# A change to a kernel

A Trainium2 kernel in raw Bass. Each change is traced through the code before it is run; then its result is given, and at the end why.

## The inputs

From the reference program:

~~~python
D_MODEL = 1024
BATCH = 1
SEQ = 512
DEPTH = 1
DEC_BATCH = 8
DEC_SEQ = 1
PAST_LEN = 4096
PAGE_SIZE = 128
D_CONV = D_MODEL
CONV_K = 31
GLA_HEADS = 4
GLA_DK = D_MODEL // 2
GLA_DV = D_MODEL
GLA_HK = GLA_DK // GLA_HEADS
GLA_HV = GLA_DV // GLA_HEADS
GLA_RANK = 16
GLA_TAU = 16.0
GLA_CHUNK = 64
D_FF = ((8 * D_MODEL // 3 + 255) // 256) * 256
N_ADA = 9
EPS = 1e-6
IN_SPLITS = (D_CONV, D_CONV, GLA_DK, GLA_DK, GLA_DV, GLA_DV, GLA_RANK, D_MODEL, D_MODEL)
N_IN = sum(IN_SPLITS)
kernel_name = 'hybrid_conformer_gla_decoder_step'
_drawn_inputs = setup_inputs
def setup_inputs(seed: int = 0) -> dict:
    key = jax.random.key(seed)
    ks = jax.random.split(key, 40)
    def nrm(k, shape, scale):
        return jax.random.normal(k, shape, dtype=jnp.float32) * scale
    def gain(k, shape):
        return 1.0 + nrm(k, shape, 0.02)
    L = DEPTH
    return {
        'x_prompt': nrm(ks[0], (BATCH, SEQ, D_MODEL), 1.0),
        'x_sample': nrm(ks[1], (DEC_BATCH, DEC_SEQ, D_MODEL), 1.0),
        'c_prompt': nrm(ks[2], (BATCH, D_MODEL), 1.0),
        'c_sample': nrm(ks[3], (DEC_BATCH, D_MODEL), 1.0),
        'state_conv': nrm(ks[4], (L, DEC_BATCH, CONV_K - 1, D_CONV), 0.5),
        'state_gla': nrm(ks[5], (L, DEC_BATCH, GLA_HEADS, GLA_HK, GLA_HV), 0.5),
        'w_ada': nrm(ks[6], (L, D_MODEL, N_ADA * D_MODEL), 0.5 * D_MODEL ** -0.5),
        'b_ada': nrm(ks[7], (L, N_ADA * D_MODEL), 0.01),
        'norm_ffn1': gain(ks[8], (L, D_MODEL)),
        'ffn1_gate': nrm(ks[9], (L, D_MODEL, D_FF), D_MODEL ** -0.5),
        'ffn1_up': nrm(ks[10], (L, D_MODEL, D_FF), D_MODEL ** -0.5),
        'ffn1_down': nrm(ks[11], (L, D_FF, D_MODEL), D_FF ** -0.5),
        'norm_mix': gain(ks[12], (L, D_MODEL)),
        'w_in': nrm(ks[13], (L, D_MODEL, N_IN), D_MODEL ** -0.5),
        'conv_w': nrm(ks[14], (L, CONV_K, D_CONV), CONV_K ** -0.5),
        'conv_b': nrm(ks[15], (L, D_CONV), 0.02),
        'conv_ln_g': gain(ks[16], (L, D_CONV)),
        'conv_ln_b': nrm(ks[17], (L, D_CONV), 0.02),
        'w_conv_out': nrm(ks[18], (L, D_CONV, D_MODEL), D_CONV ** -0.5),
        'w_alpha': nrm(ks[19], (L, GLA_RANK, GLA_DK), GLA_RANK ** -0.5),
        'b_alpha': nrm(ks[20], (L, GLA_DK), 0.1),
        'gla_norm': gain(ks[21], (L, GLA_DV)),
        'w_gla_out': nrm(ks[22], (L, GLA_DV, D_MODEL), GLA_DV ** -0.5),
        'w_out': nrm(ks[23], (L, D_MODEL, D_MODEL), D_MODEL ** -0.5),
        'norm_ffn2': gain(ks[24], (L, D_MODEL)),
        'ffn2_gate': nrm(ks[25], (L, D_MODEL, D_FF), D_MODEL ** -0.5),
        'ffn2_up': nrm(ks[26], (L, D_MODEL, D_FF), D_MODEL ** -0.5),
        'ffn2_down': nrm(ks[27], (L, D_FF, D_MODEL), D_FF ** -0.5),
        'norm_final': gain(ks[28], (D_MODEL,)),
        'w_ada_final': nrm(ks[29], (D_MODEL, 2 * D_MODEL), 0.5 * D_MODEL ** -0.5),
        'b_ada_final': nrm(ks[30], (2 * D_MODEL,), 0.01),
    }
def setup_inputs(seed=0):
    import zlib
    import numpy as np
    out = dict(_drawn_inputs(seed))
    spreads = {}
    factors = {'norm_ffn1': 8.0,
     'conv_b': 8.0,
     'conv_ln_g': 64.0,
     'conv_ln_b': 64.0,
     'gla_norm': 64.0,
     'norm_ffn2': 22.698,
     'norm_final': 7.582,
     'b_ada_final': 4.214}
    for name, (base, spread) in spreads.items():
        noise = np.random.default_rng([zlib.crc32(name.encode()), seed]).standard_normal(out[name].shape)
        drawn = base * np.exp(spread * noise) if base else spread * noise
        out[name] = __import__('jax').numpy.asarray(drawn.astype(out[name].dtype))
    for name, factor in factors.items():
        out[name] = (out[name] * factor).astype(out[name].dtype)
    return out
~~~

## The kernel

This version passes the check below. Parts that the changes do not touch are left out, as marked.

~~~python
from contextlib import ExitStack
import numpy as np
import concourse.bass as bass
from concourse import mybir
F32 = mybir.dt.float32
F32R = mybir.dt.float32r
BF16 = mybir.dt.bfloat16
U16 = mybir.dt.uint16
ALU = mybir.AluOpType
ACT = mybir.ActivationFunctionType
AX_X = mybir.AxisListType.X
P = 128
D = 1024
KT = D // P
NP = 512
NS = 8
N = NP + NS
HALF = N // 2
FF = 2816
TAPS = 31
# ... lines 21 to 32 left out
VECS = ["norm_ffn1", "norm_mix", "norm_ffn2", "norm_final", "conv_b", "conv_ln_g", "conv_ln_b",
        "gla_norm", "b_alpha"]
VROW = {name: 8 * j for j, name in enumerate(VECS)}
NVEC = 8 * 8 + 4
TAPS_AT = [1, 2, 1, 1, 2, 0, 1, 2, 1, 2, 2, 0]
# ... lines 38 to 47 stand in the diff
        self.base, self.per, self.i = base, per, i
    def __add__(self, k):
        return Lin(self.base + k, self.per, self.i)
    def half(self):
        return Lin(self.base // 2, self.per // 2, self.i)
    def value(self, mul=1, add=0):
        v = self.base * mul + add
        return v if self.i is None else self.i * (self.per * mul) + v
class Chain:
    def __init__(self, eng, sem):
        self.eng, self.sem, self.n = eng, sem, Lin(0)
# ... lines 59 to 68 left out
        self.eng.wait_ge(self.sem, self.n.value(add=-back))
# ... lines 70 to 75 left out
    with eng.Fori(0, count - peel) as i:
        yield i, peel
# ... lines 78 to 84 stand in the diff
    at, n = {}, 0
    for name, units in ([(f"{w}1_{g}", u) for g in range(3) for w, u in (("up", GROUPS[g] * 2), ("down", 8))]
                        + [("conv", 16), ("alr", 4), ("qk", 8), ("v", 8), ("gates", 24),
# ... lines 88 to 92 left out
def decoder_step(nc, a, o):
    at, UNITS = plan()
    A = {k: v for k, v in a.items()}
    with ExitStack() as ctx:
        def sb(name, shape, dt=F32):
            return ctx.enter_context(nc.sbuf_tensor(name, shape, dt))
        def overlay(*views):
            out = []
            for name, shape, dt in views[:-1]:
                with nc.sbuf_tensor(name, shape, dt) as t:
                    out.append(t)
            name, shape, dt = views[-1]
            out.append(sb(name, shape, dt))
            return out
        def sem(name):
            return ctx.enter_context(nc.semaphore(name))
# ... lines 109 to 137 left out
        SB = wk("SB").rearrange("p (c n) -> p c n", c=NC)
        ST = wk("ST").rearrange("p (b n) -> p b n", b=NS)
# ... lines 140 to 156 stand in the diff
        cw = sb("cw", [P, TAPS * KT])
# ... lines 158 to 167 stand in the diff
        walpha, alr = work[0:RANK, 0:HEADS * DK], work[0:RANK, HEADS * DK:HEADS * DK + N]
        x_rows = x[0:NS, 0:4, :].rearrange("p a n -> p (a n)")
        vs, km = x_rows[:, 0:D], x_rows[:, D:2 * D].rearrange("p (b n) -> p b n", b=NS)
        x_rows_d = nc.dram_tensor("x_rows_d", [NS, 4 * N], F32, kind="Internal").ap()
        ysrow = d[0:NS, 0:2, :].rearrange("p a n -> p (a n)")[:, 0:D]
        crow = rows[0:9, 0:D]
        xsrow = rows[0:NS, D:2 * D]
        vrow = rows[0:NVEC, 2 * D:2 * D + P]
        brow = rows[0:NADA, 2 * D + P:2 * D + 2 * P]
        cwrow = rows[0:TAPS * 4, 2 * D + 2 * P:2 * D + 4 * P].rearrange("p (g n) -> p g n", g=2)
        srow = convs[0:120, 0:2 * D].rearrange("p (g n) -> p g n", g=2)
        sT = convs[:, 2 * D:].rearrange("p (t b j) -> p t b j", t=KT, b=NS)
        def ada_slot(m):
            slot = m.base % 2
            loads = (m + (-ADA0 - slot)).half() + (ADA0 + 5) // 6 + 1
            return raw_a[:, slot], s_araw[slot], loads.value(16)
        def first_slot(i):
            slot = i % 6
            return raw_a[:, slot] if slot < 2 else raw_w[:, slot - 2], s_araw[slot], 16 * (i // 6 + 1)
        pu = [ctx.enter_context(nc.psum_tensor(f"pu{p}", [P, 2, 512], F32)) for p in range(2)]
        pg = ctx.enter_context(nc.psum_tensor("pg", [P, 4, 512], F32))
# ... lines 189 to 193 left out
        s_hi, s_lo, s_done = sem("w_hi_ready"), sem("w_lo_ready"), sem("unit_done")
        s_evac = [sem("even_unit_out_of_psum"), sem("odd_unit_out_of_psum")]
# ... lines 196 to 205 stand in the diff
        s_hf, s_hh, s_h = sem("h_full"), sem("h_hi_ready"), sem("h_split")
        s_ln = sem("conv_tiles_added")
# ... lines 208 to 245 left out
        def _(sp):
            def cols(w, c, k=KT, r0=0):
                v = w[r0:r0 + k * P, :].rearrange("(k p) n -> p k n", p=P)
                return v[:, :, bass.ds(c if isinstance(c, int) else sp.snap(c), 256)]
            def load(n, slot, src, k=KT):
# ... lines 251 to 256 stand in the diff
                w2, c2 = c2 if c2 is not None else (w, c + 256)
                load(n + 2, 1, cols(w2, c2, k, r0), k)
            def ffn(which):
                wg, wu, wd = (A[f"ffn{which}_{w}"][0] for w in ("gate", "up", "down"))
                for g in range(3):
                    r0 = sum(GROUPS[:g]) * P
                    n0 = at[f"up{which}_{g}"]
                    for i, k in bodies(sp, GROUPS[g] // 2, n0 == 0):
                        c = r0 if i is None else i * 256 + (r0 + 256 * k)
# ... lines 266 to 272 stand in the diff
            pair(Lin(at["alr"]), w_in, W_IN["a"], (w_in, W_IN["a"]))
            for name, w, c in (("qk", w_in, W_IN["q"]), ("v", w_in, W_IN["v"])):
                with sp.Fori(0, 2) as i:
# ... lines 276 to 284 left out
            for a, b in ((0, 4), (4, 6), (6, 8)):
                sp.wait_ge(s_ye, b)
                sp.dma_start(yp[:, :, a * P:b * P], ytok[:, :, a * P:b * P]).then_inc(s_fin, 16)
            sp.wait_ge(s_yse, 1)
            sp.dma_start(o["y_sample"].rearrange("b t d -> (b t) d"), ysrow).then_inc(s_fin, 16)
            sp.wait_ge(s_fin, 64)
# ... lines 291 to 298 stand in the diff
            def first_load(i):
                if i >= 6:
                    pool.wait_ge(s_ad, i - 5)
                dst, s_loaded, _ = first_slot(i)
                v = w_ada.rearrange("(k p) n -> p k n", p=P)
                pool.dma_start(dst, v[:, :, FIRST[i] * 256:FIRST[i] * 256 + 256]).then_inc(s_loaded, 16)
            nc.gpsimd.memset(ident[:], 0.0).then_inc(s_const, 1)
            nc.gpsimd.memset(ones[:], 1.0).then_inc(s_const, 1)
            pool.wait_ge(s_const, 1)
            nc.gpsimd.affine_select(out=ident[:], in_=ident[:], compare_op=ALU.not_equal, fill=1.0,
# ... lines 309 to 318 stand in the diff
            nc.gpsimd.memset(masks[:], 0.0).then_inc(s_const, 1)
            n = CONSTS_SMALL + 1
            pool.wait_ge(s_const, n)
            for l, h in enumerate(LEVELS):
                v = masks[:, l, :].rearrange("p (b e t) -> p b e t", e=2, t=h)
                nc.gpsimd.memset(v[:, :, 1, :], 1.0).then_inc(s_const, 1)
                n += 1
                for base, step in ((0, 1), (h - 1, -1)):
                    pool.wait_ge(s_const, n)
                    nc.gpsimd.affine_select(out=v, in_=v, compare_op=ALU.is_ge, fill=0.0, base=base,
                                            pattern=[[-step * 2 * h, P // (2 * h)], [0, 2], [0, h]],
                                            channel_multiplier=step).then_inc(s_const, 1)
                    n += 1
            nc.gpsimd.affine_select(out=masks[:, 7, :], in_=masks[:, 7, :], compare_op=ALU.not_equal,
# ... lines 333 to 339 stand in the diff
            with pool.Fori(0, 4) as i:
                for j in range(2):
                    ada_load(Lin(36 + j, 2, i), A["w_ada_final"], i * 512 + 256 * j)
            pool.dma_start(o["conv_s"][0, :, 0:TAPS - 2, :], A["state_conv"][0, :, 1:TAPS - 1, :]
                           ).then_inc(s_cpy, 16)
            pool.wait_ge(s_te, 5)
            pool.wait_ge(s_tp, 3 + KT)
            rows_st = A["state_conv"][0].rearrange("(g b) j f -> g (b j) f", g=2)
            for g in range(2):
                pool.dma_start(convs[0:120, g * D:(g + 1) * D], rows_st[g]).then_inc(s_ld["st"], 16)
            st_in = A["state_gla"][0].rearrange("b h k v -> h k b v")
            st_out = o["gla_s"][0].rearrange("b h k v -> h k b v")
            pool.wait_ge(s_done, at["conv"])
            pool.dma_start(walpha, A["w_alpha"][0]).then_inc(s_ld["wa"], 16)
# ... lines 354 to 357 left out
            pool.dma_start(o["conv_p"][0, 0], flat(sg[:])[0:TAPS - 1, 0:D]).then_inc(s_cst, 16)
# ... lines 359 to 383 left out
        def _(pe):
            mm = nc.tensor.matmul
            def weights_and_psum(n, p):
                pe.wait_ge(s_lo, n.value(add=1))
                if n.i is not None or n.base >= 2:
                    pe.wait_ge(s_evac[p], n.half().value())
            def unit(n, p, hi, lo, k_tiles=KT, ready=None, done=1):
                weights_and_psum(n, p)
                for k in range(k_tiles):
# ... lines 393 to 398 left out
                    for j, (w, m) in enumerate(((w_hi, hi), (w_hi, lo), (w_lo, hi))):
                        for e in range(2):
                            last = mm(pu[p][:, e, 0:HALF], w[p][:, k, :], m[:, k, e * HALF:(e + 1) * HALF],
                                      start=(k == 0 and j == 0), stop=(k == k_tiles - 1 and j == 2))
                last.then_inc(s_done, done)
            def unit_pair(n, hi, lo, s, v, between=None):
# ... lines 405 to 413 stand in the diff
                                last = mm(pu[p][:, e, 0:HALF], w[p][:, k, :], m[:, k, e * HALF:(e + 1) * HALF],
                                          start=(k == 0 and j == 0), stop=(k == KT - 1 and j == 2))
                        if k == KT - 1:
# ... lines 417 to 429 stand in the diff
                    pe.wait_ge(s_mod, m.value(add=-1))
                pe.wait_ge(s_ar, m.value(1, 1))
# ... lines 432 to 443 left out
                pe.wait_ge(s_sq, KT * (q + 1))
                sums(sg[:, 1, :], ps, start=False).then_inc(s_ss, 1)
# ... lines 446 to 486 stand in the diff
                    pe.wait_ge(s_td if t % 2 else s_te, (2 + t // 2 - 2) if t % 2 == 0 else t // 2 - 1)
                for c in range(4):
                    last = nc.tensor.transpose(pu[t % 4 // 2][:, t % 2, c * P:(c + 1) * P],
                                               xtok[:, c, t * P:(t + 1) * P], ident[:])
                last.then_inc(s_tp, 1)
            pe.wait_ge(s_ld["xs"], 16)
            for t in range(KT):
                last = nc.tensor.transpose(pg[:, 0, NS * t:NS * t + NS], xsrow[:, t * P:(t + 1) * P], ident[0:NS, 0:NS])
            last.then_inc(s_tp, 1)
            pe.wait_ge(s_ld["vec"], 16 * len(VECS))
            pe.wait_ge(s_ld["b"], 32)
            pe.wait_ge(s_ld["cw"], 32)
            nc.tensor.transpose(pg[:, 1, 0:NVEC], vrow, ident[0:NVEC, 0:NVEC])
            nc.tensor.transpose(pg[:, 1, NVEC:NVEC + NADA], brow, ident[0:NADA, 0:NADA])
            for g in range(2):
# ... lines 502 to 507 stand in the diff
            first_transpose(0)
            first_ada(2)
# ... lines 510 to 521 stand in the diff
                        (ada_transpose if c % 2 else ada)(Lin(m + c // 2, 2, i))
                for g in range(3):
                    n0 = at[f"up{which}_{g}"]
# ... lines 525 to 542 left out
            def state_transposes(t0):
                pe.wait_ge(s_ld["st"], 32)
# ... lines 545 to 731 left out
        def _(act):
            af = nc.scalar.activation
            chain = Chain(act, s_ac)
            def split_hi(n, p, slot):
                act.wait_ge(s_raw[slot], n.half().half().value(16, 16))
                nc.scalar.copy(w_hi[p][:], raw[:, slot, :, p * P:(p + 1) * P]).then_inc(s_hi, 1)
            def step(n, more=True):
                act.wait_ge(s_done, n.value(1, 1))
# ... lines 740 to 772 stand in the diff
                if t.i is not None or t.base >= 2:
                    act.wait_ge(s_sqf, t.value(add=KT * q - 1))
                if s is not None:
                    act.wait_ge(s, t.value(add=v + 1))
                af(sg[:, t.base % 2, :], tile(src, t.value()), ACT.Square).then_inc(s_sq, 1)
# ... lines 778 to 783 left out
            def modulate(j, sc, sh, tiles=range(KT)):
                for t in tiles:
                    act.wait_ge(s_xn, KT * j + t + 1)
                    full = sg[:, t % 2, 0:NP]
                    af(full, full, ACT.Identity, bias=mod[:, 8 * sh + t, 0:1], scale=mod[:, 8 * sc + t, 0:1]
                       ).then_inc(s_hf, 1)
                    act.wait_ge(s_hf, KT * j + t + 1)
                    nc.scalar.copy(h_hi[:, t, 0:NP], full).then_inc(s_hh, 1)
            act.dma_start(crow[0:1, :], A["c_prompt"]).then_inc(s_ld["c"], 16)
            act.dma_start(crow[1:9, :], A["c_sample"]).then_inc(s_ld["c"], 16)
# ... lines 794 to 851 stand in the diff
                    for i, k0 in bodies(act, GROUPS[g] // 2, n0 == 0):
                        for c in range(4):
                            n = Lin(n0 + 4 * k0 + c, 4, i)
# ... lines 855 to 859 left out
                            else:
                                act.wait_ge(s_evac[c % 2], n.half().value(1, 1))
# ... lines 862 to 864 left out
                    n0 = at[f"down{which}_{g}"]
# ... lines 866 to 881 left out
            def conv_units(i, n0, per):
                for c in range(4):
                    n = Lin(n0 + c, per, i)
                    step(n)
                    if c < 2:
                        if i is not None:
                            act.wait_ge(s_evac[c], n.half().value())
# ... lines 889 to 899 left out
            act.wait_ge(s_done, n + 1)
            for e in (1, 0):
                nc.scalar.copy(alr[:, e * HALF:(e + 1) * HALF], pu[0][0:RANK, e, 0:HALF]).then_inc(s_evac[e], 2)
            for c in range(2):
                act.wait_ge(s_raw[1], Lin(n).half().half().value(16, 16))
# ... lines 905 to 1013 left out
            def o_roots(h):
# ... lines 1015 to 1019 left out
                af(lb[:, h:h + 2, :], lb[:, h:h + 2, :], ACT.Exp, scale=-0.5).then_inc(s_om, 1)
            o_roots(0)
            for i, k in bodies(act, 2, 1):
# ... lines 1023 to 1026 left out
                for c in range(4):
# ... lines 1028 to 1033 left out
                    nc.scalar.copy(tile(o_hi, t.value()), tile(qk, t.value())).then_inc(s_oh, 1)
            with act.Fori(0, 2) as i:
                for c in range(4):
                    step(Lin(at["ygla"] + c, 4, i))
                    act.wait_ge(s_mf, i * 4 + (c + 1))
                    nc.scalar.copy(tile(h_hi, i * 4 + c), sg[:, c % 2, :]).then_inc(s_mh, 1)
# ... lines 1040 to 1052 left out
            nc.scalar.copy(ysrow.rearrange("p (e n) -> p e n", e=2), pu[0][0:NS, :, :]).then_inc(s_yse, 1)
        @block.vector
        def _(dve):
# ... lines 1056 to 1058 left out
            def split_lo(n, p, slot):
                dve.wait_ge(s_raw[slot], n.half().half().value(16, 16))
                dve.wait_ge(s_hi, n.value(1, 1))
                V.tensor_tensor(w_lo[p][:], raw[:, slot, :, p * P:(p + 1) * P], w_hi[p][:].bitcast(F32),
                                ALU.subtract).then_inc(s_lo, 1)
            def step(n, more=True):
                dve.wait_ge(s_done, n.value(1, 1))
                if more:
                    c = n.base % 4
                    split_lo(n + 2, c % 2, ((c + 2) // 2) % 2)
            def psum(p):
                return pu[p][:, :, 0:HALF]
            def part(j):
# ... lines 1072 to 1086 stand in the diff
                bias = vt[:, NVEC + 2 * m:NVEC + 2 * m + 2].unsqueeze(2).to_broadcast([P, 2, 10])
                V.tensor_tensor(mod[:, 2 * m:2 * m + 2, :], pg[:, i % 2, 0:20].rearrange("p (t c) -> p t c", t=2),
# ... lines 1089 to 1106 left out
            def add_square(q, t):
                dve.wait_ge(s_sq, t.value(add=KT * q + 1))
                if t.i is None and t.base == 0:
                    V.tensor_copy(sg[:, 2, :], sg[:, 0, :]).then_inc(s_sqf, 1)
                else:
                    dve.wait_ge(s_sqf, t.value(add=KT * q))
                    V.tensor_tensor(sg[:, 2, :], sg[:, 2, :], sg[:, t.base % 2, :], ALU.add).then_inc(s_sqf, 1)
            def last_square(q):
                dve.wait_ge(s_sqf, KT * (q + 1) - 1)
                dve.sem_inc(s_sqf, 1)
# ... lines 1117 to 1130 left out
            def first_tiles(t):
                for k in (t, t + 1):
                    if k >= 2:
                        dve.wait_ge(s_h, k - 1)
                    V.tensor_tensor(sg[:, k % 2, 0:NP], x[:, k, 0:NP], sg[:, 3, 0:NP], ALU.mult).then_inc(s_xn, 1)
                two = slice(t, t + 2)
                rs = sg[:, 3, NP:N].unsqueeze(1).to_broadcast([P, 2, NS])
                chain.link(V.tensor_tensor(hs[:, two, :], x[:, two, NP:N], rs, ALU.mult))
                chain.link(V.tensor_tensor(hs[:, two, :], hs[:, two, :], part(SC1)[:, two, 1:9], ALU.mult))
                chain.link(V.tensor_tensor(hs[:, two, :], hs[:, two, :], part(SH1)[:, two, 1:9], ALU.add))
                chain.link(V.tensor_copy(h_hi[:, two, NP:N], hs[:, two, :]))
                V.tensor_tensor(h_lo[:, two, NP:N], hs[:, two, :], h_hi[:, two, NP:N].bitcast(F32), ALU.subtract)
                for k in (t, t + 1):
                    dve.wait_ge(s_hh, k + 1)
                    V.tensor_tensor(h_lo[:, k, 0:NP], sg[:, k % 2, 0:NP], h_hi[:, k, 0:NP].bitcast(F32),
                                    ALU.subtract).then_inc(s_h, 1)
            def modulate(j, sc, sh, final=False):
                rstd(j + 1)
                dve.wait_ge(s_rstd, j + 1)
                def samples():
                    rs = sg[:, 3, NP:N].unsqueeze(1).to_broadcast([P, KT, NS])
                    chain.link(V.tensor_tensor(hs[:], x[:, :, NP:N], rs, ALU.mult))
                    chain.link(V.tensor_tensor(hs[:], hs[:], part(sc)[:, :, 1:9], ALU.mult))
                    if final:
                        V.tensor_tensor(x[:, :, NP:N], hs[:], part(sh)[:, :, 1:9], ALU.add).then_inc(s_ys, 1)
                    else:
                        chain.link(V.tensor_tensor(hs[:], hs[:], part(sh)[:, :, 1:9], ALU.add))
                        chain.link(V.tensor_copy(h_hi[:, :, NP:N], hs[:]))
                        V.tensor_tensor(h_lo[:, :, NP:N], hs[:], h_hi[:, :, NP:N].bitcast(F32), ALU.subtract)
                def normed(t):
                    if final and t >= 2:
                        dve.wait_ge(s_yn, t - 1)
                    if not final and t >= 2:
                        dve.wait_ge(s_h, KT * j + t - 1)
                    V.tensor_tensor(sg[:, t % 2, 0:NP], x[:, t, 0:NP], sg[:, 3, 0:NP], ALU.mult).then_inc(s_xn, 1)
                def staged(t):
                    dve.wait_ge(s_yt, t + 2)
                    V.tensor_copy(ytok[:, :, t * P:(t + 1) * P], pg[:, t % 4, :].rearrange("p (c n) -> p c n", c=4)
                                  ).then_inc(s_ye, 1)
                normed(0)
                for t in range(KT):
                    if t + 1 < KT:
                        normed(t + 1)
                    if t == 0:
                        samples()
                    if final:
                        staged(t)
                    if not final:
                        dve.wait_ge(s_hh, KT * j + t + 1)
                        V.tensor_tensor(h_lo[:, t, 0:NP], sg[:, t % 2, 0:NP], h_hi[:, t, 0:NP].bitcast(F32),
                                        ALU.subtract).then_inc(s_h, 1)
            def residual(n, m, gt):
                p = n.base % 2
                g = lambda a, b: flat(mod[:, bass.ds(m + 8 * gt, 1), a:b])
                ps = pu[p]
                V.scalar_tensor_tensor(tile(x, m, 0, HALF), ps[:, 0, 0:HALF], g(0, 1), tile(x, m, 0, HALF),
                                       ALU.mult, ALU.add)
                V.scalar_tensor_tensor(tile(x, m, HALF, NP), ps[:, 1, 0:NP - HALF], g(0, 1), tile(x, m, HALF, NP),
                                       ALU.mult, ALU.add)
# ... lines 1190 to 1199 stand in the diff
            dve.wait_ge(s_tp, 2 + KT)
            V.tensor_copy(x[:, :, NP:N], pg[:, 0, 0:KT * NS].rearrange("p (t n) -> p t n", n=NS)).then_inc(s_td, 1)
            dve.wait_ge(s_tp, 3 + KT)
            chain.link(V.tensor_copy(vt[:], pg[:, 1, 0:NVEC + NADA]))
            V.tensor_copy(cw[:], pg[:, 1, 160:160 + TAPS * KT]).then_inc(s_td, 1)
            gains = vt[:, 0:VROW["norm_final"] + KT]
# ... lines 1206 to 1212 stand in the diff
            for t in range(4, KT - 1):
# ... lines 1214 to 1244 stand in the diff
                    a1 = a0 + sum(GROUPS[:g])
                    for i, k0 in bodies(dve, GROUPS[g] // 2, n0 == 0):
                        for c in range(4):
                            n = Lin(n0 + 4 * k0 + c, 4, i)
                            step(n)
                            if c >= 2:
                                p = c % 2
                                s = sg[:, p, :]
                                dve.wait_ge(s_evac[p], (n + (-2)).half().value(1, 1))
# ... lines 1254 to 1256 left out
                                V.tensor_tensor(tile(f_lo, t.value()), s, tile(f_hi, t.value()).bitcast(F32),
                                                ALU.subtract).then_inc(s_a, 1)
                            ada_part(c, ADA_UP[g] + 2 * k0, i)
                    if g == 0:
                        gate_of(gt)
# ... lines 1262 to 1274 stand in the diff
                                n = Lin(n0 + c, 4, i)
                                step(n)
                                residual(n, i * 4 + c, gt)
# ... lines 1278 to 1297 left out
            def conv_units(i, n0, per, t0, taps=False):
                for c in range(4):
                    n = Lin(n0 + c, per, i)
                    step(n)
                    if c >= 2:
                        p = c % 2
                        dve.wait_ge(s_evac[p], (n + (-2)).half().value(1, 1))
# ... lines 1305 to 1317 left out
            for c in range(2):
                dve.wait_ge(s_raw[1], Lin(n).half().half().value(16, 16))
                dve.wait_ge(s_hi, n + 3 + c)
                dve.sem_inc(s_lo, 1)
# ... lines 1322 to 1412 left out
            with dve.Fori(0, 2) as i:
                conv.loop(i, 46)
                chain.loop(i, 5)
                for hh in range(2):
                    h = Lin(hh, 2, i)
                    for s in range(6):
# ... lines 1419 to 1482 left out
                        done, more = sum(TAPS_AT[:c]), sum(TAPS_AT[:c + 1])
# ... lines 1484 to 1515 left out
            for t in range(KT):
# ... lines 1517 to 1519 left out
                V.tensor_tensor(h_lo[:, t, :], d[:, t, :], h_hi[:, t, :].bitcast(F32), ALU.subtract).then_inc(s_h, 1)
            def o_rstd(h):
# ... lines 1522 to 1524 left out
                refine(lb[:, h, :], pg[:, 2 * (h % 2):2 * (h % 2) + 2, 0:HALF], DV).then_inc(s_or, 1)
            def yconv_unit(t):
                step(t + at["yconv"])
                m = halves(tile(work_t, t.value(add=KT)))
                V.scalar_tensor_tensor(m, m, 1.0, psum(t.base % 2), ALU.add, ALU.mult).then_inc(s_evac[t.base % 2], 1)
# ... lines 1530 to 1534 left out
            for i, k in bodies(dve, 2, 1):
# ... lines 1536 to 1542 left out
                for c in range(4):
# ... lines 1544 to 1549 left out
                    V.tensor_tensor(ot, ot, tile(lb, Lin(2 * k + c // 2, 2, i).value()), ALU.mult).then_inc(s_ox, 1)
# ... lines 1551 to 1557 left out
            with dve.Fori(0, 2) as i:
                for c in range(4):
# ... lines 1560 to 1565 left out
                    dve.wait_ge(s_evac[c % 2], n.half().value(1, 1))
                    V.tensor_tensor(s, s, tile(work_t, t + KT), ALU.add).then_inc(s_mf, 1)
                    dve.wait_ge(s_mh, i * 4 + (c + 1))
                    V.tensor_tensor(tile(h_lo, t), s, tile(h_hi, t).bitcast(F32), ALU.subtract).then_inc(s_mp, 1)
            dve.wait_ge(s_xr, 16)
# ... lines 1571 to 1581 stand in the diff
            scale_of(SCF, "norm_final")
            modulate(4, SCF, SHF, final=True)
_INS = ["x_prompt", "x_sample", "c_prompt", "c_sample", "state_conv", "state_gla", "w_ada", "b_ada", "norm_ffn1",
# ... lines 1585 to 1599 left out
~~~

## The check

Each version is built for the chip and then run in the instruction-level simulator with its race detector on. The run must end, and the outputs must be finite and agree with the reference within bounds. A version can fail by a data race, a semaphore race, a deadlock, NaN or inf, wrong values, a read of memory that it has not written, or a refusal by the build. The simulator fills memory that was never written with NaN and refuses most reads of bytes that still belong to an earlier tile. The race detector takes semaphore waits and drains, with what follows from them, as order. Queue order serves between TensorE's matmuls and transposes, except in the row-tile case below; on another engine it does not order a compute instruction's write after an earlier compute instruction's read, whatever the distance. It also counts as data races, when nothing orders them, two engines on one PSUM bank and 32-partition quadrant, reads included; two matmuls from different row tiles of one tiling mode into one bank and quadrant; and two Pool instructions in which different Q7 cores both read or both write the same 16 partitions, the cores being counted from each operand's start partition. A wait on an engine's compute instruction covers its earlier compute instructions. Most reads of SBUF or PSUM bytes last written under another tensor's name are refused, padding included.

## Change 1, to the kernel above

~~~diff
--- before.py
+++ after.py
@@ -38,10 +38,11 @@
 TAPS2_AT = [0, 0, 1, 1, 1, 2, 0, 0, 1, 1, 1, 0]
 HIDDEN0 = 2
 LN_EXP, SILU, SIGMOID, EXP_TANH = "natural_log_exp_and_others", "silu_and_others", "sigmoid_and_others", "exp_and_others"
-CONSTS = 30
+CONSTS = 32
 CONSTS_START = 3
-CONSTS_SMALL = 7
+CONSTS_SMALL = 9
 NADA = 88
+CG = 32
 (SH1, SC1, GT1, SH2, SC2, GT2, SH3, SC3, GT3, SHF, SCF) = range(11)
 class Lin:
     def __init__(self, base, per=0, i=None):
@@ -78,7 +79,6 @@
 ADA0 = 8
 ADA_SLABS = NADA // 2
 FIRST = [4, 0, 5, 1, 6, 2, 7, 3]
-SPLIT_AT = [2, 4, 5, 6]
 ADA_UP = [ADA0, ADA0 + GROUPS[0] + 4, ADA0 + GROUPS[0] + GROUPS[1] + 8]
 ADA_DOWN = [ADA_UP[g] + GROUPS[g] for g in range(3)]
 def plan():
@@ -140,17 +140,15 @@
         raw_w = work[:, 0:4 * KT * 256].rearrange("p (s k n) -> p s k n", s=4, k=KT)
         work_t = work[:].rearrange("p (t n) -> p t n", t=2 * KT)
         t_gg, t_gc = work_t[:, 0:KT, :], work_t[:, KT:, :]
-        wa0, qk = overlay(("wa0", [P, 2, KT, 256], F32R), ("qk", [P, KT, N], F32))
+        qk = sb("qk", [P, KT, N])
         xtok, convs, vtok, ytok, o_lo = overlay(
             ("xtok", [P, 4, D], F32), ("convs", [P, 2 * D + KT * NS * TAPS], F32),
             ("vtok", [P, NC, D], F32), ("ytok", [P, 4, D], F32), ("o_lo", [P, KT, N], F32R))
-        rows, wa1, o_hi, u = overlay(("rows", [P, 2 * D + 4 * P], F32), ("wa1", [P, 2, KT, 256], F32R),
-                                ("o_hi", [P, KT, N], F32R),
+        rows, o_hi, u = overlay(("rows", [P, 2 * D + 4 * P], F32), ("o_hi", [P, KT, N], F32R),
                                 ("u", [P, KT, UP], F32))
         raw_a, d = overlay(("raw_a", [P, 2, KT, 256], F32), ("d", [P, KT, N], F32))
         lb = sb("lb", [P, HEADS, N])
-        wa = [wa0, wa1]
-        rows_a = lb[0:20, 0:2, 0:256]
+        rows_a = lb[:, 0:2, 0:256]
         sg = sb("sg", [P, 4, N])
         mod = sb("mod", [P, NADA, 10])
         vt = sb("vt", [P, NVEC + NADA])
@@ -158,10 +156,9 @@
         masks = sb("masks", [P, len(LEVELS) + 1, P], BF16)
         ident = sb("ident", [P, P])
         ones = sb("ones", [P, P])
-        sel = sb("sel", [20, 10])
+        sel = sb("sel", [P, 10])
         eps = sb("eps", [P, 1])
-        c_f = sb("c_f", [P, KT, 10])
-        c_hl = sb("c_hl", [P, KT, 20], F32R)
+        c_f = sb("c_f", [P, KT, CG])
         t8 = sb("t8", [P, 2, NS])
         hs = sb("hs", [P, KT, NS])
         ks8 = sb("ks8", [NS, DK])
@@ -196,10 +193,9 @@
         s_const = sem("consts_ready")
         s_ld = {k: sem("loaded_" + k) for k in ("x", "c", "xs", "vec", "b", "cw", "st", "wa")}
         s_tp, s_te, s_td = sem("start_transposed"), sem("start_read_by_act"), sem("start_read_by_dve")
-        s_cf, s_c = sem("c_ready"), sem("c_split")
+        s_cf = sem("c_cleared")
         s_araw = [sem(f"ada_raw{j}_loaded") for j in range(6)]
-        s_afree = sem("ada_slabs_found_free")
-        s_wah, s_wal, s_ad = sem("ada_hi_ready"), sem("ada_lo_ready"), sem("ada_rows_in_psum")
+        s_ad = sem("ada_rows_in_psum")
         s_ar, s_at, s_mod = sem("ada_rows_ready"), sem("ada_rows_transposed"), sem("modulation_ready")
         s_sq, s_sqf, s_ss = sem("square_ready"), sem("square_added"), sem("sums_in_psum")
         s_root, s_rstd, s_xn = sem("root_ready"), sem("rstd_ready"), sem("x_times_rstd")
@@ -251,6 +247,8 @@
                 if n.i is not None or n.base >= 4:
                     sp.wait_ge(s_lo, n.value(add=-2))
                     sp.sem_inc(s_free, 1)
+                elif n.base == 2:
+                    sp.wait_ge(s_araw[0], 32)
                 sp.dma_start(raw[:, slot, 0:k, :], src).then_inc(s_raw[slot], 16)
             def pair(n, w, c, c2=None, k=KT, r0=0):
                 load(n, 0, cols(w, c, k, r0), k)
@@ -266,7 +264,18 @@
                         pair(Lin(n0 + 4 * k, 4, i), wg, c, (wu, c))
                     with sp.Fori(0, 2) as i:
                         pair(Lin(at[f"down{which}_{g}"], 4, i), wd, i * 512, k=GROUPS[g], r0=r0)
-            sp.wait_ge(s_araw[4], 16)
+            sp.dma_start(xsrow, A["x_sample"].rearrange("b t d -> (b t) d")).then_inc(s_ld["xs"], 16)
+            for name in VECS:
+                v = A[name] if name == "norm_final" else A[name][0]
+                r = v.shape[0] // P
+                sp.dma_start(vrow[VROW[name]:VROW[name] + r, :], v.rearrange("(r n) -> r n", n=P)
+                             ).then_inc(s_ld["vec"], 16)
+            sp.dma_start(brow[0:72, :], A["b_ada"][0].rearrange("(r n) -> r n", n=P)).then_inc(s_ld["b"], 16)
+            sp.dma_start(brow[72:88, :], A["b_ada_final"].rearrange("(r n) -> r n", n=P)).then_inc(s_ld["b"], 16)
+            cwr = A["conv_w"][0].rearrange("j (t n) -> (j t) n", n=P)
+            for g in range(2):
+                sp.dma_start(cwrow[:, g, :], cwr[g * 124:(g + 1) * 124, :]).then_inc(s_ld["cw"], 16)
+            sp.wait_ge(s_araw[1], 16)
             ffn(1)
             with sp.Fori(0, 4) as i:
                 pair(Lin(at["conv"], 4, i), w_in, i * 256 + W_IN["cb"], (w_in, i * 256 + W_IN["ca"]))
@@ -291,8 +300,7 @@
         @block.gpsimd
         def _(pool):
             def ada_load(m, w, c):
-                pool.wait_ge(s_wal, m.value(add=-5))
-                pool.sem_inc(s_afree, 1)
+                pool.wait_ge(s_ad, m.value(add=-1))
                 dst, s_loaded, _ = ada_slot(m)
                 v = w.rearrange("(k p) n -> p k n", p=P)
                 pool.dma_start(dst, v[:, :, bass.ds(c, 256)]).then_inc(s_loaded, 16)
@@ -309,10 +317,10 @@
                                     base=0, pattern=[[-1, P]], channel_multiplier=1).then_inc(s_const, 1)
             first_load(0)
             nc.gpsimd.memset(sel[:], 0.0).then_inc(s_const, 1)
-            for j in range(2):
+            for j in range(4):
                 pool.wait_ge(s_const, CONSTS_START + 1 + j)
                 nc.gpsimd.affine_select(out=sel[:], in_=sel[:], compare_op=ALU.not_equal, fill=1.0,
-                                        base=-10 * j, pattern=[[-1, 10]], channel_multiplier=1).then_inc(s_const, 1)
+                                        base=-CG * j, pattern=[[-1, 10]], channel_multiplier=1).then_inc(s_const, 1)
             nc.gpsimd.memset(eps[:], EPS).then_inc(s_const, 1)
             for i in range(1, 8):
                 first_load(i)
@@ -333,7 +341,6 @@
                                     fill=1.0, base=0, pattern=[[-1, P]], channel_multiplier=1
                                     ).then_inc(s_const, 1)
             assert n + 1 == CONSTS
-            pool.wait_ge(s_ad, ADA0)
             with pool.Fori(0, (36 - ADA0) // 2) as i:
                 for j in range(2):
                     ada_load(Lin(ADA0 + j, 2, i), w_ada, i * 512 + 256 * (ADA0 + j))
@@ -405,9 +412,9 @@
                 for p in range(2):
                     weights_and_psum(n + p, p)
                 for k in range(KT):
+                    if between is not None:
+                        between(k)
                     pe.wait_ge(s, v + k + 1)
-                    if k == 1 and between is not None:
-                        between()
                     for p in range(2):
                         for j, (w, m) in enumerate(((w_hi, hi), (w_hi, lo), (w_lo, hi))):
                             for e in range(2):
@@ -417,13 +424,16 @@
                             last.then_inc(s_done, 1)
             def ada(m):
                 slot = m.base % 2
+                src, s_loaded, v = ada_slot(m)
                 pe.wait_ge(s_ar, m.value(add=-1))
-                pe.wait_ge(s_wal, m.value(1, -3))
+                pe.wait_ge(s_loaded, v)
+                ada_rows_of(src, slot).then_inc(s_ad, 1)
+            def ada_rows_of(src, slot):
                 for k in range(KT):
-                    for j in range(2):
-                        last = mm(pg[0:20, 2 + slot, 0:256], c_hl[:, k, :], wa[slot][:, j, k, :],
-                                  start=(k == 0 and j == 0), stop=(k == KT - 1 and j == 1))
-                last.then_inc(s_ad, 1)
+                    g = k % 4
+                    last = mm(pg[CG * g:CG * (g + 1), 2 + slot, 0:256], c_f[:, k, :], src[:, k, :],
+                              start=(k < 4), stop=(k >= 4), tile_position=(0, CG * g))
+                return last
             def ada_transpose(m):
                 slot = m.base % 2
                 if m.i is not None or m.base >= 2:
@@ -446,41 +456,24 @@
             def first_ada(i):
                 if i >= 2:
                     pe.wait_ge(s_ar, i - 1)
-                rows_ps = pg[:, 2 + i % 2, 0:256]
-                if i in SPLIT_AT:
-                    j = SPLIT_AT.index(i)
-                    pe.wait_ge(s_c, 2)
-                    pe.wait_ge(s_wal, j + 1)
-                    for k in range(KT):
-                        for e in range(2):
-                            last = mm(rows_ps[0:20], c_hl[:, k, :], wa[j % 2][:, e, k, :],
-                                      start=(k == 0 and e == 0), stop=(k == KT - 1 and e == 1))
-                else:
-                    src, s_loaded, v = first_slot(i)
-                    pe.wait_ge(s_te, 1)
-                    pe.wait_ge(s_loaded, v)
-                    for k in range(KT):
-                        last = mm(rows_ps[0:10], c_f[:, k, :], src[:, k, :], start=(k == 0), stop=(k == KT - 1))
-                last.then_inc(s_ad, 1)
+                src, s_loaded, v = first_slot(i)
+                pe.wait_ge(s_te, 1)
+                pe.wait_ge(s_loaded, v)
+                ada_rows_of(src, i % 2).then_inc(s_ad, 1)
             def first_transpose(i):
                 slot = i % 2
                 pe.wait_ge(s_ar, i + 1)
                 if i >= 2:
                     pe.wait_ge(s_mod, i - 1)
                 for e in range(2):
-                    half = slice(e * P, (e + 1) * P)
-                    if i in SPLIT_AT:
-                        last = mm(pg[:, slot, 10 * e:10 * e + 10], rows_a[:, slot, half], sel[:], start=True, stop=True)
-                    else:
-                        last = nc.tensor.transpose(pg[:, slot, 10 * e:10 * e + 10], rows_a[0:10, slot, half],
-                                                   ident[0:10, 0:10])
+                    last = mm(pg[:, slot, 10 * e:10 * e + 10], rows_a[:, slot, e * P:(e + 1) * P], sel[:],
+                              start=True, stop=True)
                 last.then_inc(s_at, 1)
             pe.wait_ge(s_const, CONSTS_START)
             pe.wait_ge(s_ld["c"], 32)
             for t in range(KT):
                 last = nc.tensor.transpose(pg[:, 0, 10 * t:10 * t + 9], crow[:, t * P:(t + 1) * P], ident[0:9, 0:9])
             last.then_inc(s_tp, 1)
-            first_ada(0)
             pe.wait_ge(s_ld["x"], 64)
             for t in range(KT):
                 if t >= 4:
@@ -502,6 +495,7 @@
                 last = nc.tensor.transpose(pg[:, 1, 160 + g * 124:160 + g * 124 + 124], cwrow[:, g, :],
                                            ident[0:124, 0:124])
             last.then_inc(s_tp, 1)
+            first_ada(0)
             first_ada(1)
             pe.wait_ge(s_const, CONSTS_SMALL)
             pe.wait_ge(s_td, 6)
@@ -510,12 +504,18 @@
             first_transpose(1)
             pe.wait_ge(s_te, 5)
             norm_sums(0, pu[1])
-            for i in range(3, ADA0):
+            for i in range(3, ADA0 - 2):
                 first_ada(i)
                 first_transpose(i - 1)
-            def rest():
-                first_transpose(ADA0 - 1)
-                pe.wait_ge(s_const, CONSTS)
+            first_transpose(ADA0 - 3)
+            def rest(k):
+                if k == 4:
+                    first_ada(ADA0 - 2)
+                    first_ada(ADA0 - 1)
+                elif k == 6:
+                    first_transpose(ADA0 - 2)
+                    first_transpose(ADA0 - 1)
+                    pe.wait_ge(s_const, CONSTS)
             def ffn(which):
                 def ada_part(c, m, i):
                     if which == 1:
@@ -740,33 +740,18 @@
                 if more:
                     c = n.base % 4
                     split_hi(n + 2, c % 2, ((c + 2) // 2) % 2)
-            def ada_split(m):
-                act.wait_ge(s_ad, m.value(add=-1))
-                src, s_loaded, v = ada_slot(m)
-                act.wait_ge(s_loaded, v)
-                nc.scalar.copy(wa[m.base % 2][:, 0], src).then_inc(s_wah, 1)
-            def first_split(j):
-                i = SPLIT_AT[j]
-                if j == 1:
-                    act.wait_ge(s_tp, 3 + KT)
-                if j >= 2:
-                    act.wait_ge(s_ad, SPLIT_AT[j - 2] + 1)
-                src, s_loaded, v = first_slot(i)
-                act.wait_ge(s_loaded, v)
-                nc.scalar.copy(wa[j % 2][:, 0], src).then_inc(s_wah, 1)
             def first_rows(i):
                 slot = i % 2
-                r = 20 if i in SPLIT_AT else 10
                 if i >= 2:
                     act.wait_ge(s_at, i - 1)
                 act.wait_ge(s_ad, i + 1)
-                nc.scalar.copy(rows_a[0:r, slot], pg[0:r, 2 + slot, 0:256]).then_inc(s_ar, 1)
+                nc.scalar.copy(rows_a[:, slot], pg[:, 2 + slot, 0:256]).then_inc(s_ar, 1)
             def ada_rows(m):
                 slot = m.base % 2
                 if m.i is not None or m.base >= 2:
                     act.wait_ge(s_at, m.value(add=-1))
                 act.wait_ge(s_ad, m.value(1, 1))
-                nc.scalar.copy(rows_a[:, slot], pg[0:20, 2 + slot, 0:256]).then_inc(s_ar, 1)
+                nc.scalar.copy(rows_a[:, slot], pg[:, 2 + slot, 0:256]).then_inc(s_ar, 1)
             def psum(p):
                 return pu[p][:, :, 0:HALF]
             def square(q, t, src, s=None, v=0):
@@ -794,58 +779,39 @@
             xp = A["x_prompt"][0].rearrange("(c p) d -> c p d", p=P)
             for c in range(4):
                 act.dma_start(xtok[:, c, :], xp[c]).then_inc(s_ld["x"], 16)
-            act.dma_start(xsrow, A["x_sample"].rearrange("b t d -> (b t) d")).then_inc(s_ld["xs"], 16)
-            for name in VECS:
-                v = A[name] if name == "norm_final" else A[name][0]
-                r = v.shape[0] // P
-                act.dma_start(vrow[VROW[name]:VROW[name] + r, :], v.rearrange("(r n) -> r n", n=P)
-                              ).then_inc(s_ld["vec"], 16)
-            act.dma_start(brow[0:72, :], A["b_ada"][0].rearrange("(r n) -> r n", n=P)).then_inc(s_ld["b"], 16)
-            act.dma_start(brow[72:88, :], A["b_ada_final"].rearrange("(r n) -> r n", n=P)).then_inc(s_ld["b"], 16)
-            cwr = A["conv_w"][0].rearrange("j (t n) -> (j t) n", n=P)
-            for g in range(2):
-                act.dma_start(cwrow[:, g, :], cwr[g * 124:(g + 1) * 124, :]).then_inc(s_ld["cw"], 16)
             act.wait_ge(s_cf, 1)
             act.wait_ge(s_tp, 1)
             af(c_f[:, :, 0:9], pg[:, 0, 0:80].rearrange("p (t n) -> p t n", n=10)[:, :, 0:9], ACT.Silu
                ).then_inc(s_te, 1)
-            act.wait_ge(s_te, 1)
-            nc.scalar.copy(c_hl[:, :, 0:10], c_f[:]).then_inc(s_c, 1)
             act.preload_act_table_set(LN_EXP)
             for t in range(0, KT, 2):
                 act.wait_ge(s_tp, 2 + t)
                 nc.scalar.copy(x[:, t, 0:NP], pu[t % 4 // 2][:, 0, :]).then_inc(s_te, 1)
-            first_split(0)
-            first_rows(0)
             act.wait_ge(s_te, 5)
             act.wait_ge(s_td, 5)
             for t in range(0, 4):
                 square(0, Lin(t), x)
-            first_rows(1)
+            first_rows(0)
             for t in range(4, KT):
                 square(0, Lin(t), x)
-            first_split(1)
+            first_rows(1)
             first_rows(2)
             rstd(1, SILU, pu[1])
+            modulate(0, SC1, SH1, range(0, 2))
             first_rows(3)
-            first_split(2)
             first_rows(4)
-            first_split(3)
+            modulate(0, SC1, SH1, range(2, 4))
             first_rows(5)
-            modulate(0, SC1, SH1, range(0, 2))
-            first_rows(6)
             split_hi(Lin(0), 0, 0)
             split_hi(Lin(1), 1, 0)
-            modulate(0, SC1, SH1, range(2, 4))
+            modulate(0, SC1, SH1, range(4, 6))
+            first_rows(6)
             first_rows(7)
-            modulate(0, SC1, SH1, range(4, KT))
-            for m in range(ADA0, ADA0 + 2):
-                ada_split(Lin(m))
+            modulate(0, SC1, SH1, range(6, KT))
             def ffn(which):
                 def ada_part(c, m, i):
                     if which == 1 and c % 2 == 0:
                         ada_rows(Lin(m + c // 2, 2, i))
-                        ada_split(Lin(m + c // 2 + 2, 2, i))
                 for g in range(3):
                     n0 = at[f"up{which}_{g}"]
                     a0 = (which - 1) * (FF // P) + sum(GROUPS[:g])
@@ -1072,15 +1038,6 @@
                 return mod[:, 8 * j:8 * j + 8, :]
             def vec(r):
                 return vt[:, r:r + KT].unsqueeze(2).to_broadcast([P, KT, 10])
-            def ada_split(m):
-                slot = m.base % 2
-                dve.wait_ge(s_wah, m.value(1, -3))
-                V.tensor_tensor(wa[slot][:, 1], ada_slot(m)[0], wa[slot][:, 0].bitcast(F32), ALU.subtract
-                                ).then_inc(s_wal, 1)
-            def first_split(j):
-                dve.wait_ge(s_wah, j + 1)
-                V.tensor_tensor(wa[j % 2][:, 1], first_slot(SPLIT_AT[j])[0], wa[j % 2][:, 0].bitcast(F32), ALU.subtract
-                                ).then_inc(s_wal, 1)
             def first_out(i):
                 m = FIRST[i]
                 dve.wait_ge(s_at, i + 1)
@@ -1190,10 +1147,13 @@
                 V.tensor_tensor(t8[:, p, :], ps[:, 1, NP - HALF:HALF], g(1, 9), ALU.mult).then_inc(s_evac[p], 1)
                 dve.wait_ge(s_evac[p], n.half().value(1, 1))
                 V.tensor_tensor(tile(x, m, NP, N), tile(x, m, NP, N), t8[:, p, :], ALU.add).then_inc(s_x, 1)
+            def last_residual(n, m, gt, more=True):
+                dve.wait_ge(s_done, n.value(1, 1))
+                residual(n, m, gt)
+                if more:
+                    step(n)
             V.memset(c_f[:], 0.0).then_inc(s_cf, 1)
             V.memset(t8[:], 0.0).then_inc(s_a, HIDDEN0)
-            dve.wait_ge(s_c, 1)
-            V.tensor_tensor(c_hl[:, :, 10:20], c_f[:], c_hl[:, :, 0:10].bitcast(F32), ALU.subtract).then_inc(s_c, 1)
             for t in range(1, KT, 2):
                 dve.wait_ge(s_tp, 2 + t)
                 V.tensor_copy(x[:, t, 0:NP], pu[t % 4 // 2][:, 1, :]).then_inc(s_td, 1)
@@ -1206,7 +1166,6 @@
             chain.link(V.tensor_scalar(gains, gains, -0.5 / D, None, ALU.mult))
             gains = vt[:, VROW["conv_ln_g"]:VROW["conv_ln_g"] + KT]
             chain.link(V.tensor_scalar(gains, gains, -0.5 / D, None, ALU.mult))
-            first_split(0)
             for t in range(4):
                 add_square(0, Lin(t))
             first_out(0)
@@ -1214,31 +1173,24 @@
                 add_square(0, Lin(t))
             last_square(0)
             first_out(1)
-            first_split(1)
             rstd(1, pu[1])
             dve.wait_ge(s_rstd, 1)
+            first_tiles(0)
             first_out(2)
-            first_split(2)
             first_out(3)
-            first_split(3)
-            first_tiles(0)
+            first_tiles(2)
             first_out(4)
             first_out(5)
             split_lo(Lin(0), 0, 0)
             split_lo(Lin(1), 1, 0)
-            first_tiles(2)
+            first_tiles(4)
             first_out(6)
-            first_tiles(4)
             first_out(7)
             first_tiles(6)
-            for m in range(ADA0, ADA0 + 2):
-                ada_split(Lin(m))
             def ffn(which, gt):
                 def ada_part(c, m, i):
                     if which == 1 and c % 2:
                         ada_out(Lin(m + c // 2, 2, i))
-                    elif which == 1:
-                        ada_split(Lin(m + c // 2 + 2, 2, i))
                 a0 = (which - 1) * (FF // P)
                 for g in range(3):
                     n0 = at[f"up{which}_{g}"]
@@ -1262,13 +1214,16 @@
                     n0 = at[f"down{which}_{g}"]
                     if g == 2:
                         q = (1, 4)[which - 1]
-                        for c in range(8):
+                        for c in range(KT - 1):
                             step(Lin(n0 + c), n0 + c + 2 < UNITS)
                             residual(Lin(n0 + c), c, gt)
                             if c:
                                 add_square(q, Lin(c - 1))
                             ada_part(c, ADA_DOWN[g], None)
+                        add_square(q, Lin(KT - 2))
                         last_square(q)
+                        last_residual(Lin(n0 + KT - 1), KT - 1, gt, n0 + KT + 1 < UNITS)
+                        ada_part(KT - 1, ADA_DOWN[g], None)
                     else:
                         with dve.Fori(0, 2) as i:
                             for c in range(4):
@@ -1571,11 +1526,15 @@
             for i, k in bodies(dve, 2, 1):
                 for c in range(4):
                     n = Lin(at["out"] + 4 * k + c, 4, i)
+                    if c == 3 and i is not None:
+                        add_square(3, Lin(KT - 2))
+                        last_square(3)
+                        last_residual(n, Lin(4 * k + c, 4, i).value(), GT2)
+                        continue
                     step(n)
                     residual(n, Lin(4 * k + c, 4, i).value(), GT2)
                     if i is not None or c:
                         add_square(3, Lin(4 * k + c - 1, 4, i))
-            last_square(3)
             scale_of(SC3, "norm_ffn2")
             modulate(3, SC3, SH3)
             ffn(2, GT3)
~~~

### Trace

1. Hunks, in order.
- Constants: `CONSTS` 32, `CONSTS_SMALL` 9, new `CG = 32`; `SPLIT_AT` goes.
- Tensors: `wa0`, `wa1`, `c_hl` go; `c_f` is [P, 8, 32]; `sel` is [P, 10]; `rows_a` spans 128 partitions of `lb`.
- Semaphores `s_c`, `s_afree`, `s_wah`, `s_wal` go.
- SP: the small input loads move here from ACT; `load` gains `s_araw[0] >= 32`; the start wait becomes `s_araw[1] >= 16`.
- Pool: `ada_load` waits `s_ad`; `sel` gets four selects; the `s_ad >= 8` wait goes.
- PE: `ada_rows_of` writes four column tiles of `pg` bank 2+slot; `between(k)`; slabs 6 and 7 move inside the first `unit_pair`; `first_ada(0)` comes later.
- ACT and DVE: splits go, the start is reordered.
- DVE: `last_residual`; `last_square(q)` now precedes the eighth residual in ffn and in `out`.

2. Constants. Three at start, the `sel` memset, four selects and `eps` make 3+1+4+1 = 9. Select j fills where p - 32j - i = 0, so `sel[32j+i, i]` = 1 for i in 0..9. Each select waits for 4+j, one after another. The total rises by two, 30 to 32, matching `CONSTS`.

3. Column tiles. For k=0..3, g=k and `start=True`; for k=4..7, g=k-4, accumulating, `stop=True`. Could the start of g=1 clear g=0's bits? PSUM's accumulation page in the Trainium skill makes the cleared zone one bank times the written quadrants; each group owns partitions 32g..32g+31, so no. All tiles use row 0 with K=128, so no pair of row tiles shares the bank. The output starts at 32g, matching `tile_position=(0, CG*g)`.

4. Unwritten bytes? `V.memset(c_f[:], 0.0)` covers all 32 columns, and Silu fills 0:9 after `s_cf`. Every one of the 128 output partitions is written; rows 10..31 of each quadrant are 0. ACT copies all 128 into `rows_a`, so the matmul with `sel` reads only written data and sums the four partial results. Both operands are fp32. That closes the arithmetic.

5. Slab slots. `first_load(6)` waits `s_ad >= 1` and `first_load(7)` waits `s_ad >= 2`, after `ada` 0 and 1 read those slots. `ada_load(8)` waits 7, which means slab 6 was read from slot 0; `ada_load(9)` waits 8. A middle m=20 waits 19: slab 18, same slot, is done. The last, m=43, waits 42, slab 41. `ada_slot(8)` demands (8+5)//6+1 = 3 loads, 48: loads 0, 6, 8. No two loads of one slot are in flight together, since the reader between them waited for the earlier full count. SP's `s_araw[0] >= 32` can be met only by load 6, because load 8 follows its reader.

6. Start, can it deadlock? ACT squares 0..3 need `s_sqf` up to 2, supplied by DVE. `first_rows(0)` needs `s_ad` 1; PE issues `first_ada(0)` once the transposes are done, and these need only copies placed earlier. DVE `first_out(0)` needs `s_at` 1, which needs `s_ar` 1 and `s_td` 6, all earlier. ACT square 6 needs `s_sqf` 5 from DVE after `first_out(0)`. `first_rows(2)` needs `s_ad` 3, and PE reaches it after transpose 0. No cycle.

7. After `rstd`. PE: ada 3, tr 2, ada 4, tr 3, ada 5, tr 4, tr 5. tr 3 needs `s_ar` 4; ACT `first_rows(3)` follows tiles 0 and 1, fed by `first_tiles(0)`, which needs no more of PE. tr 5 needs rows 5, after tiles 2 and 3, after `first_out(3)`, which needs `s_at` 4 from tr 3. Then `split_lo` 0 and 1 let PE in. At k=4 `first_ada(6)` needs `s_ar` 5 and `first_ada(7)` needs 6, both present. At k=6 tr 6 needs `s_ar` 7: ACT gets there past tiles 4 and 5, which DVE supplies before `first_out(6)`. tr 7 needs `s_mod` 6. Closed.

8. Is `mod` ready for each pair? FIRST gives slabs 4, 0 to tiles 0 and 1; 5, 1 to 2 and 3; 6, 2 to 4 and 5; 7, 3 to 6 and 7. Each `first_tiles(t)` follows `first_out(t+1)`. ACT reads `mod` after `s_xn`, an increment of a later DVE instruction. DVE's own read follows a `chain` wait.

9. Moved loads. `xs`, `vec`, `b`, `cw` go to disjoint parts of `rows`; PE waits 16, 144, 32, 32, each the full total. The row counts are unchanged. Space: `c_f` grows 704 bytes and `c_hl` returned 640; small.

10. Removed split readers. `raw_a` shares bytes with `d`. Slabs 8..41 run in ffn 1, and 42 and 43 are handled in lines left out. PE now reads `raw_a` itself for them, where DVE formerly read it in ffn. Whether the first write of `d` follows is not printed.

11. Last residual, q=1. DVE: seven units, `add_square(1, Lin(6))`, `last_square(1)`, then wait `s_done` for unit 7, residual 7, split, `ada_part(7)`. Cycle? Square 6 needs `s_x` from residual 6 and `s_sqf` 13, both done. PE unit 7 needs `split_lo` from step 5 and the evacuation of unit 5. Square 7 follows residual 7, and the final sums wait `pe.wait_ge(s_sq, KT * (q + 1))`. No cycle.

12. What did `s_sqf` 16 cover earlier? It also implied that residual 7 had read `pu[1]`; `ada_out(41)` reads `pg` bank 1. If the first half of `norm_sums` waits only `s_sqf` and writes one of those banks, PE can collide with DVE. Its default `ps` and first wait stand in left-out lines. Banks 2 and 3 would be safe, since ACT's rows were read before transpose 41. This one stays open.

13. `out`, q=3: the looped body runs once, so `add_square(3, Lin(6))` names the same tile as before; `last_square(3)` runs once, then unit 7, its residual and `step(n)`. There is no ada traffic; only `pu[1]` could matter.

14. Weighing. The printed dependencies, counts, quadrants and values hold. The riskiest new access is the first half of the sums against DVE's late reads of `pu[1]` and `pg` bank 1; no printed line closes it, and no printed line breaks it. The new `raw_a` reads by PE of slabs 8..41 are closed by `pool.wait_ge(s_ad, m.value(add=-1))`; those of slabs 42 and 43 against `d` stay open, as in step 10. The forecast is a pass, with a data race as the main alternative.

Verdict before the run: it passes the check (chance of passing: 66 in 100).

### Result

The version passed the check. It also gave the right result on a Trainium2 chip.

## Why change 1 passed

A near version deadlocked:

~~~text
DeadlockException: Deadlock detected!
simulate(): machine quiescent with 10 timeline(s) still parked — deadlock:
  Core 0: DVE waits for ACT, ACT waits for DVE.
  The program has branches, so an instruction said to be still to come may never run.
  Core 0: DVE is stuck at I-9626 (TensorTensor, kernel.py:1019): w_hi_ready (Sem103) is 0 and must be >= 1. ACT I-7874 (TensorCopy, kernel.py:729) would add 1, but comes 6 instructions after I-7863, where ACT is stuck; 115 more instructions would add to it.
[cut]
~~~

From that version to this one (the hunks that bear on the fault; 4 others are left out):

~~~diff
--- before.py
+++ after.py
@@ -790,14 +798,15 @@
             first_rows(2)
             rstd(1, SILU, pu[1])
+            modulate(0, SC1, SH1, range(0, 2))
             first_rows(3)
-            modulate(0, SC1, SH1, range(0, 2))
             first_rows(4)
+            modulate(0, SC1, SH1, range(2, 4))
             first_rows(5)
-            modulate(0, SC1, SH1, range(2, 4))
+            split_hi(Lin(0), 0, 0)
+            split_hi(Lin(1), 1, 0)
+            modulate(0, SC1, SH1, range(4, 6))
             first_rows(6)
-            split_hi(Lin(0), 0, 0)
             first_rows(7)
-            split_hi(Lin(1), 1, 0)
-            modulate(0, SC1, SH1, range(4, KT))
+            modulate(0, SC1, SH1, range(6, KT))
             def ffn(which):
                 def ada_part(c, m, i):
@@ -1167,14 +1176,14 @@
             rstd(1, pu[1])
             dve.wait_ge(s_rstd, 1)
+            first_tiles(0)
             first_out(2)
             first_out(3)
-            first_tiles(0)
+            first_tiles(2)
             first_out(4)
             first_out(5)
             split_lo(Lin(0), 0, 0)
             split_lo(Lin(1), 1, 0)
-            first_tiles(2)
+            first_tiles(4)
             first_out(6)
-            first_tiles(4)
             first_out(7)
             first_tiles(6)
~~~

The easiest break was the start order between ACT and DVE.

The near version's ACT ran `modulate(0, SC1, SH1, range(2, 4))` before `split_hi(Lin(0), 0, 0)`. Its DVE ran `split_lo(Lin(0), 0, 0)` before `first_tiles(2)`. `split_lo` waits `s_hi >= 1`, which only `split_hi` gives. `modulate` for tile 2 waits `s_xn >= 3`, which only `first_tiles(2)` gives. Each engine runs its stream in order, so neither gets past its wait.

The message names the first wait: DVE at a TensorTensor with `w_hi_ready` 0, needed 1, and the ACT copy that would add it still ahead of where ACT is stuck. ACT's own wait is cut; it is likely that one on `s_xn`.

Here DVE runs `first_tiles(2)` before `split_lo(Lin(0), 0, 0)`, and ACT runs both `split_hi` calls before `modulate(0, SC1, SH1, range(4, 6))`, whose tiles DVE makes only after both `split_lo` calls. The producer stands first on both sides.

PE also fits. `first_ada(6)` and `first_ada(7)` come at k == 4, needing `s_ar` 5 and 6, and the transposes at k == 6. The rule comes from the code's waits and the message.

The trace in hindsight. The forecast was right. Step 7 decided it, as the walk of the start order after `rstd`. 

Step 7 is thin at the critical place: it says `split_lo` 0 and 1 "let PE in" without setting their `s_hi` waits against ACT's place between `modulate` of tiles 2, 3 and of tiles 4, 5. That pair is what the near version had wrong.

The pass settles for the checker the doubts of step 10 (`raw_a` against `d`) and step 12 (late reads of `pu[1]` and `pg` bank 1). Both rested on left-out lines. The named possible race is not in this version by the detector; the correct chip result alone would not show that.

To carry over. When a change reorders the start sequences of two engines that feed each other, list both streams side by side and check, for every wait in one, that its producer in the other does not stand behind a wait on something still ahead in the first, weight splits included.
